# A change to a kernel

A Trainium2 kernel in raw Bass. Each change is traced through the code before it is run; then its result is given, and at the end why.

## The inputs

From the reference program:

~~~python
D_MODEL = 1024
BATCH = 1
SEQ = 512
DEPTH = 2
DEC_BATCH = 8
DEC_SEQ = 4
PAST_LEN = 2048
PAGE_SIZE = 128
N_EVEN = (DEPTH + 1) // 2
N_ODD = DEPTH // 2
HEAD_DIM = 64
A_HEADS = 8
A_KV_HEADS = 2
A_GROUP = A_HEADS // A_KV_HEADS
A_Q_W = A_HEADS * HEAD_DIM
A_KV_W = A_KV_HEADS * HEAD_DIM
WINDOW = 128
N_BUCKETS = 32
MAX_DISTANCE = 128
SG_GROUPS = 4
SG_GROUP_DIM = 128
SG_WIDTH = SG_GROUPS * SG_GROUP_DIM
CHUNK = 128
IN_EVEN = A_Q_W + 2 * A_KV_W + 2 * SG_WIDTH
MIX_EVEN = A_Q_W + SG_WIDTH
C_WIDTH = 512
CONV_WIDTH = 3
MLA_HEADS = 8
NOPE_DIM = 64
ROPE_DIM = 32
V_DIM = 64
Q_LORA = 768
KV_LORA = 256
ROPE_THETA = 10000.0
MLA_BLOCK = 128
IN_ODD = 3 * C_WIDTH + Q_LORA + KV_LORA + ROPE_DIM
MIX_ODD = C_WIDTH + MLA_HEADS * V_DIM
D_FF = 2816
EPS = 1e-6
NEG = -1e30
kernel_name = 'hybrid_swa_sgu_conv_mla_decoder_step'
~~~

The reference program's inputs, by name, type and shape:

~~~text
x_prompt: float32 [1, 512, 1024]
x_sample: float32 [8, 4, 1024]
cache_swa_k: float32 [1, 8, 128, 2, 64]
cache_swa_v: float32 [1, 8, 128, 2, 64]
state_conv: float32 [1, 8, 2, 512]
cache_mla_ckv: float32 [1, 160, 128, 256]
cache_mla_kpe: float32 [1, 160, 128, 32]
page_table: int32 [8, 16]
rel_bias: float32 [32, 8]
ffn1_norm: float32 [2, 1024]
ffn1_w_gate: float32 [2, 1024, 2816]
ffn1_w_up: float32 [2, 1024, 2816]
ffn1_w_down: float32 [2, 2816, 1024]
mix_norm: float32 [2, 1024]
ffn2_norm: float32 [2, 1024]
ffn2_w_gate: float32 [2, 1024, 2816]
ffn2_w_up: float32 [2, 1024, 2816]
ffn2_w_down: float32 [2, 2816, 1024]
even_w_in: float32 [1, 1024, 1792]
even_w_out: float32 [1, 1024, 1024]
attn_sinks: float32 [1, 8]
sgu_ln_g: float32 [1, 512]
sgu_ln_b: float32 [1, 512]
sgu_w: float32 [1, 4, 128, 128]
sgu_b: float32 [1, 4, 128]
odd_w_in: float32 [1, 1024, 2592]
odd_w_out: float32 [1, 1024, 1024]
conv_w: float32 [1, 3, 512]
mla_q_norm: float32 [1, 768]
mla_w_uq: float32 [1, 768, 768]
mla_kv_norm: float32 [1, 256]
mla_w_uk: float32 [1, 256, 8, 64]
mla_w_uv: float32 [1, 256, 8, 64]
final_norm: float32 [1024]
~~~

## The kernel

This version passes the check below. Parts that the changes do not touch are left out, as marked.

~~~python
from contextlib import ExitStack
import numpy as np
import concourse.bass as bass
from concourse import mybir
F32 = mybir.dt.float32
F32R = mybir.dt.float32r
I32 = mybir.dt.int32
ACT = mybir.ActivationFunctionType
ALU = mybir.AluOpType
AX = mybir.AxisListType.X
P = 128
D = 1024
SEQ = 512
DB, DS = 8, 4
NS = DB * DS
T = SEQ + NS
TH = T // 2
DT = D // P
# ... lines 19 to 25 left out
GROUP = 4
WIN = 128
# ... lines 28 to 51 left out
EVEN_IN = 14
K_TILE, V_TILE, Q_TILE, U_TILE = 4, 5, 6, 10
UNITS = ((1, 0), (2, 0), (0, None), (1, 1), (2, 1), ("sample", None), (3, 0), (3, 1))
SAMPLE = 5
FIRST_UNIT = 8
ODD_IN = 3 * CT + QT + KT + 1
# ... lines 58 to 72 left out
def decoder_step(nc, d):
    ctx = ExitStack()
    with ctx:
# ... lines 76 to 97 left out
        gate = place("gate", [P, T])
# ... lines 99 to 105 left out
        ident = place("ident", [P, P])
# ... lines 107 to 120 left out
        mix_hi = put("mix_hi", [P, DT, T], F32R)
        mix_lo = put("mix_lo", [P, DT, T], F32R)
# ... lines 123 to 125 left out
        v_cache = put("v_cache", [P, DB, P])
# ... lines 127 to 163 left out
        v_new = put("v_new", [DS, DB, P])
        prob_s = at("prob_s", [P, 2, WIN + DS], F32, rms.manual_sbuf_range[0])
        o_s = put("o_s", [P, 2, P])
        prob_st = put("prob_st", [P, 2, P])
        prob_st2 = put("prob_st2", [DS, 2, P])
# ... lines 169 to 225 left out
        for s, t in enumerate((mix_hi, mix_lo)):
# ... lines 227 to 241 left out
        ps = ctx.enter_context(nc.psum_tensor("ps", [P, 8, 512], F32))
# ... lines 243 to 289 left out
        mix_done = sem("mix_done")
# ... lines 291 to 307 left out
        swa_biased = sem("swa_biased")
# ... lines 309 to 311 left out
        swa_turned = sem("swa_turned")
        swa_copied = sem("swa_copied")
# ... lines 314 to 363 left out
        def unit_heads(k):
            n, pair = UNITS[k]
            if k == SAMPLE:
                return range(2)
            return range(HEADS) if n == 0 else range(GROUP * pair, GROUP * (pair + 1))
        def unit_view(k, t3d):
            return t3d[:].rearrange("p h (a k) -> p (h a) k", a=2) if UNITS[k][0] == 0 else t3d[:]
# ... lines 371 to 373 left out
        S_EVEN, S_ODD = START["even"], START["odd"]
        EVEN_OUT, ODD_UQ = S_EVEN + EVEN_IN, S_ODD + ODD_IN
        ODD_OUT = ODD_UQ + HEADS
        LAST_G, LAST_U = S_EVEN + SGT, S_EVEN + 2 * SGT
# ... lines 378 to 384 stand in the diff
        SWA_TILES, SGU_TILES = list(range(GROUP)), list(range(GROUP, DT))
        CONV_TILES, MLA_TILES = list(range(CT)), list(range(CT, DT))
        TURN_ORDER = [(j, i) for j in range(BLOCKS) for i in range(j, BLOCKS)]
# ... lines 388 to 457 left out
        def _(sp):
# ... lines 459 to 474 left out
            def load_matrix(start, w, first=0, end=None):
                for t in range(first, w.shape[0] if end is None else end):
# ... lines 477 to 483 left out
            sp.dma_start(d["o_kc"], d["k_nat"][:, DS:WIN]).then_inc(copied, 16)
            sp.dma_start(d["o_vc"], d["v_nat"][:, DS:WIN]).then_inc(copied, 16)
            load_matrix(EVEN_OUT, d["even_out"])
# ... lines 487 to 509 left out
        def _(pe):
            def panel(n, slot, rhs_hi, rhs_lo, tiles, wait_input=None, m=P, begin=True, end=True, token_halves=(0, 1), stop=None, first=False):
                if begin:
                    if not first:
                        pe.wait_ge(w_lo_done, n + 1)
                    if not (isinstance(n, int) and n < 2):
                        pe.wait_ge(acc_read, n - 1)
                for t in tiles:
                    if wait_input is not None:
                        wait_input(t)
                    hi, lo = w_hi[slot][:, t * m:(t + 1) * m], w_lo[slot][:, t * m:(t + 1) * m]
                    for w, r, one in ((hi, rhs_hi, 0), (hi, rhs_lo, 1), (lo, rhs_hi, 2)):
                        for a in token_halves:
                            last = pe.matmul(acc[slot][0:m, a, 0:TH], w, r[:, t, a * TH:(a + 1) * TH],
                                             start=(begin and t == tiles[0] and one == 0),
                                             stop=((end if stop is None else stop) and t == tiles[-1] and one == 2))
                if end:
                    last.then_inc(panel_done, 1)
# ... lines 528 to 539 left out
            def ffn(start, f, norm):
                for c in range(CHUNKS):
# ... lines 542 to 544 left out
                    if c == 0:
# ... lines 546 to 551 left out
                        panel(n0, n0 % 2, hx_hi, hx_lo, range(DT), split_input, first=(f == 0))
                        if f:
                            stats(sumsq_steps(norm))
                        panel(n0 + 1, (n0 + 1) % 2, hx_hi, hx_lo, range(DT))
# ... lines 556 to 559 left out
                    with pe.Fori(i0, FT) as i:
                        for s in range(2):
                            panel(n0 + 2 * i + s, (n0 + s) % 2, hx_hi, hx_lo, range(DT))
# ... lines 563 to 567 left out
                    panel(n1, n1 % 2, hid_hi, hid_lo, range(FT), hidden)
                    panel(n1 + 1, (n1 + 1) % 2, hid_hi, hid_lo, range(FT))
                    with pe.Fori(1, DT // 2) as i:
                        for s in range(2):
                            panel(n1 + 2 * i + s, (n1 + s) % 2, hid_hi, hid_lo, range(FT))
            def mixer_out_begin(start, tiles, pieces, which=(0, 1)):
                pe.wait_ge(mix_done, pieces)
                for t in which:
                    panel(start + t, (start + t) % 2, mix_hi, mix_lo, tiles, end=False)
            def mixer_out(start, early, late, pieces, token_halves=(0, 1)):
                pe.wait_ge(mix_done, pieces)
                for t in range(2):
                    panel(start + t, (start + t) % 2, mix_hi, mix_lo, late, begin=False, token_halves=token_halves)
                for t in range(2, DT):
                    panel(start + t, (start + t) % 2, mix_hi, mix_lo, early + late)
# ... lines 583 to 585 left out
            def turn_g(tt):
                rows = P if tt < BLOCKS else NS
                if tt == 0:
                    pe.wait_ge(gelu_done, SGT)
                    pe.wait_ge(rms_done, stat(1))
                if tt == 2:
                    pe.wait_ge(shift_done, 2)
                if tt >= 4:
                    pe.wait_ge(v_ln_read, tt - 3)
                for g in range(SGT):
                    last = pe.transpose(ps[0:rows, 4 + tt % 4, g * P:(g + 1) * P], pre[:, g, tt * P:tt * P + rows], ident[:])
                last.then_inc(g_turned, 1)
            def gate_matmul(g):
                b0 = 2 * (g % 2)
                if g == 0:
                    pe.wait_ge(acc_read, EVEN_OUT - 1)
                    pe.wait_ge(v_ln_done, 5)
                if g == 1:
                    pe.wait_ge(v_tok_done, 2)
                if g >= 2:
                    pe.wait_ge(mix_ready, g - 1)
                for c in range(BLOCKS):
                    pe.matmul(ps[:, b0, c * P:(c + 1) * P], v_ln[:, c, g * P:(g + 1) * P], sgu_w[:, g, :], start=True, stop=True)
                pe.matmul(ps[:, b0 + 1, 0:NS], v_ln[0:NS, 4, g * P:(g + 1) * P], sgu_ws[:, g, :], start=True, stop=True)\
                  .then_inc(gate_sum, 1)
# ... lines 611 to 620 left out
            def turn_v():
                pe.wait_ge(acc_read, S_EVEN + V_TILE + 1)
                pe.wait_ge(v_ln_read, 3)
                for n in range(BLOCKS):
                    last = pe.transpose(ps[:, 6, n * P:(n + 1) * P], pre[:, V_TILE, n * P:(n + 1) * P], ident[:])
                last.then_inc(v_turned, 1)
            def turn_v_new():
                pe.wait_ge(acc_read, EVEN_OUT)
                for b in range(DB):
                    last = pe.transpose(ps[0:DS, 2 + b // 4, (b % 4) * P:(b % 4 + 1) * P],
                                        pre[:, V_TILE, SEQ + b * DS:SEQ + (b + 1) * DS], ident[:])
                last.then_inc(v_turned, 1)
            def unit_score(k):
                n = UNITS[k][0]
                if k + FIRST_UNIT < EVEN_IN:
                    pe.wait_ge(acc_read, S_EVEN + FIRST_UNIT + k)
                if k == 0:
                    pe.wait_ge(v_ln_read, 5)
# ... lines 639 to 645 stand in the diff
                    for b in range(DB):
                        r = NS * (b % 4)
                        pe.matmul(ps[r:r + NS, 4 + b // 4, 0:WIN], q_bd[:, b, :], k_cache[:, b, :], start=True, stop=True)
                        last = pe.matmul(ps[r:r + NS, 4 + b // 4, WIN:WIN + DS], q_bd[:, b, :],
                                         pre[:, K_TILE, SEQ + b * DS:SEQ + (b + 1) * DS], start=True, stop=True)
                else:
                    keys_from = max(n - 1, 0) * WIN
                    wide = (n + 1) * WIN - keys_from
                    for i in range(len(unit_heads(k))):
                        if n == 0:
                            r, tile = HD * (i // GROUP), Q_TILE + i % GROUP
                        else:
                            r, tile = HD * (i // 2), Q_TILE + 2 * UNITS[k][1] + i % 2
                        at0 = 4 * 512 + i * wide
                        last = pe.matmul(ps_flat[:, at0:at0 + wide], pre[r:r + HD, tile, n * WIN:(n + 1) * WIN],
                                         pre[r:r + HD, K_TILE, keys_from:(n + 1) * WIN], start=True, stop=True)
                last.then_inc(swa_scored, 1)
# ... lines 663 to 669 stand in the diff
                for part in range(2):
                    if k == SAMPLE:
                        for g in range(2):
# ... lines 673 to 679 stand in the diff
                            src = p[:, part * GROUP + i, :] if n == 0 else p[:, i, part * WIN:(part + 1) * WIN]
                            last = pe.transpose(ps[:, 6 - part, i * WIN:(i + 1) * WIN], src, ident[:])
                    last.then_inc(swa_turned, 1)
            def unit_values(k):
                n, pair = UNITS[k]
                pe.wait_ge(swa_copied, 2 * (k + 1))
# ... lines 686 to 696 stand in the diff
                                         prob_t_of(k)[:, kv, :, :], start=True, stop=True)
                else:
                    for part in range(2):
                        for kv in range(2):
                            last = pe.matmul(ps[kv * HD:(kv + 1) * HD, 7, pair * 2 * WIN:(pair + 1) * 2 * WIN],
                                             v_tok[:, n - 1 + part, kv * HD:(kv + 1) * HD],
                                             prob_t_of(k)[:, part, 2 * kv:2 * kv + 2, :], start=(part == 0), stop=(part == 1))
                last.then_inc(swa_out, 1)
            def turn_sample():
                pe.wait_ge(o_s_copied, 1)
                for g in range(2):
                    last = pe.transpose(ps[:, 7, (2 + g) * P:(3 + g) * P], o_s[:, g, :], ident[:])
                last.then_inc(o_s_turned, 1)
            def even_out_begin(t):
                n = EVEN_OUT + t
                pe.wait_ge(mix_done, even_piece("gate", 3) + 1)
                panel(n, n % 2, mix_hi, mix_lo, SGU_TILES, end=False)
                panel(n, n % 2, mix_hi, mix_lo, SWA_TILES, begin=False, end=False, token_halves=(0,), stop=True)
            def even():
                def split_input(t):
                    pe.wait_ge(hx_done, DT + t + 1)
                for t in range(EVEN_IN):
                    n = S_EVEN + t
                    k = t - FIRST_UNIT
                    if k < 0:
# ... lines 722 to 730 stand in the diff
                    if t == 0:
                        stats(sumsq_steps(1))
                        pe.wait_ge(even_landed, EVEN_LOADS)
                    if t == 1:
# ... lines 735 to 739 left out
                        turn_g(2)
                        turn_g(3)
                    if t == SGT + 2:
                        turn_g(4)
# ... lines 744 to 765 stand in the diff
                    pe.wait_ge(kf_done, 2 * p - 1)
                for c in range(KT):
                    last = pe.matmul(ps[:, 4 + p % 2, :], w_uk[:, c, p * P:(p + 1) * P], ckv[:, c, 0:SEQ],
                                     start=(c == 0), stop=(c == KT - 1))
                last.then_inc(kf_ready, 1)
# ... lines 771 to 779 left out
            def mla_score(h, first=0, end=BLOCKS):
# ... lines 781 to 784 left out
                for k in range(first, end):
# ... lines 786 to 790 left out
            def mla_turn(h, k):
# ... lines 792 to 797 left out
                for n, (j, i) in enumerate(TURN_ORDER[4 * k:4 * k + 4]):
                    last = pe.transpose(ps[:, 3, n * P:(n + 1) * P], p_mla[:, i * (i + 1) // 2 + j, :], ident[:])
                last.then_inc(mla_turned, 1)
            def mla_values(h):
                if h == 0:
                    pe.wait_ge(vm_done, BLOCKS)
                if h >= 2:
                    pe.wait_ge(mix_done, MLA_PIECE + h - 1)
# ... lines 806 to 818 left out
            def absorb_turn():
                pe.wait_ge(absorb_copied, 2)
                for g in range(2):
                    for j in range(2):
                        pe.transpose(ps[0:QK, 3, (2 * j + g) * P:(2 * j + g + 1) * P], qt[:, g, j * QK:(j + 1) * QK], ident[:])
                    pe.transpose(ps[0:NOPE, 6, g * P:(g + 1) * P], qt[:, g, 2 * QK:KV_LORA], ident[:])
                    for c in range(KT):
                        last = pe.transpose(ps[:, 7, (2 * c + g) * P:(2 * c + g + 1) * P], qt[:, g, c * P:(c + 1) * P], ident[:])
                last.then_inc(qa_ready, 1)
            def turn_new():
                pe.wait_ge(qa_done, 1)
                for c in range(KT):
                    last = pe.transpose(ps[0:NS, 6, c * P:(c + 1) * P], ckv[:, c, SEQ:T], ident[:])
# ... lines 832 to 840 left out
            def turn_new_probs():
                pe.wait_ge(new_exp, GROUPS)
                for g in range(GROUPS):
                    last = pe.transpose(ps[0:NS, 7, g * P:(g + 1) * P], p_n[:, g, :], ident[:])
# ... lines 845 to 867 left out
            def turn_row(r):
# ... lines 869 to 875 left out
                for k in range(4):
                    last = pe.transpose(ps[:, 6, k * P:(k + 1) * P], p_s[:, k * PAGE:(k + 1) * PAGE], ident[:])
# ... lines 878 to 888 left out
            def turn_latents(g):
                pe.wait_ge(o_tok_done, g + 1)
                pe.wait_ge(s_copied, min(ROWS * (g + 1) + 1, ALL_ROWS))
                for c in range(KT):
                    last = pe.transpose(ps[:, 6, c * P:(c + 1) * P], o_acc[g][:, c * P:(c + 1) * P], ident[:])
                last.then_inc(o_turned, 1)
            def out_begin(t):
                n = ODD_OUT + t
                pe.wait_ge(mix_done, MLA_PIECE + HEADS)
                panel(n, n % 2, mix_hi, mix_lo, CONV_TILES, end=False)
                panel(n, n % 2, mix_hi, mix_lo, MLA_TILES, begin=False, end=False, token_halves=(0,), stop=True)
# ... lines 900 to 932 left out
            def odd():
                def split_input(t):
                    pe.wait_ge(hx_done, 4 * DT + t + 1)
                for t in range(ODD_IN):
                    n = S_ODD + t
                    panel(n, n % 2, hx_hi, hx_lo, range(DT), split_input if t == 0 else None)
# ... lines 939 to 943 left out
                for h in range(HEADS):
# ... lines 945 to 947 left out
                    panel(n, n % 2, cq_hi, cq_lo, range(QT), split_cq if h == 0 else None)
# ... lines 949 to 973 left out
                mixer_out(ODD_OUT, CONV_TILES, MLA_TILES, EVEN_PIECES + ODD_PIECES, token_halves=(1,))
# ... lines 975 to 982 left out
        def _(act):
            def split_hi(n, slot, cols):
# ... lines 985 to 987 left out
                act.activation(w_hi[slot][:, 0:cols], raw[slot][:, 0:cols], ACT.Copy).then_inc(w_hi_done, 1)
# ... lines 989 to 997 left out
            def input_hi(norm, m):
                act.activation(tile_of(hx_hi, m), tile_of(x, m), ACT.Copy, scale=gains[:, norm, bass.ds(m, 1)])\
                   .then_inc(hx_hi_done, 1)
            def first_tile():
# ... lines 1002 to 1006 left out
                act.activation(halves(gate[:]), acc_of(0), ACT.Copy).then_inc(acc_read, 1)
# ... lines 1008 to 1012 left out
                act.activation(halves(up[:]), acc_of(1), ACT.Copy).then_inc(acc_read, 1)
                act.wait_ge(first_scaled, 1)
                act.activation(silu[:], gate[:], ACT.Silu).then_inc(silu_done, 1)
                act.wait_ge(prod_ready, 1)
                act.activation(hid_hi[:, 0, :], prod[:], ACT.Copy).then_inc(hid_hi_done, 1)
            def ffn(start, f, norm):
                for c in range(CHUNKS):
                    n0 = start + c * (2 * FT + DT)
                    h0 = (f * CHUNKS + c) * FT
                    def tile(i, cols):
                        split_hi(n0 + 2 * i + 2, n0 % 2, cols)
                        act.wait_ge(acc_read, n0 + 2 * i + 1)
                        act.activation(silu[:], gate[:], ACT.Silu).then_inc(silu_done, 1)
                        split_hi(n0 + 2 * i + 3, (n0 + 1) % 2, cols)
                        act.wait_ge(prod_ready, h0 + i + 1)
                        act.activation(tile_of(hid_hi, i), prod[:], ACT.Copy).then_inc(hid_hi_done, 1)
# ... lines 1029 to 1049 left out
            def mixer_out(start, norm):
                for m in range(DT):
                    split_next(start + m)
                    act.wait_ge(acc_read, start + m + 1)
                    input_hi(norm + 1, m)
            def mix_upper(out, src, ready, count):
                act.wait_ge(ready, count)
                act.activation(out, src, ACT.Copy).then_inc(mix_hi_done, 1)
            def unit_exps(k):
                c0 = unit_cols(k).start
                act.wait_ge(swa_max, k + 1)
                if k == SAMPLE:
                    rows = [prob_s[:, g, :] for g in range(2)]
                else:
                    rows = [unit_view(k, prob[k % 2])[:, i, :] for i in range(len(unit_heads(k)))]
                for i, p in enumerate(rows):
                    act.activation(p, p, ACT.Exp, bias=nmax[:, c0 + i:c0 + i + 1], accum_out=rsum[:, c0 + i:c0 + i + 1])
                act.activation(esink[:, c0:c0 + len(rows)], dsink[:, c0:c0 + len(rows)], ACT.Exp).then_inc(swa_exp, 1)
            def unit_copies(k):
                if k >= 2:
                    act.wait_ge(swa_out, k - 1)
                for part in range(2):
                    act.wait_ge(swa_turned, 2 * k + part + 1)
                    if k != SAMPLE:
                        act.activation(prob_t_of(k)[:, part, :, :].rearrange("p h q -> p (h q)"), ps[:, 6 - part, :], ACT.Copy).then_inc(swa_copied, 1)
# ... lines 1075 to 1081 stand in the diff
                    act.wait_ge(o_s_turned, 1)
                    for kv in range(2):
                        r = kv * HD
                        last = act.activation(mix_hi[r:r + HD, 0:GROUP, SEQ:T].rearrange("p h (b t) -> p b h t", b=DB),
                                              ps[r:r + HD, 7, 2 * P:4 * P].rearrange("p (b g h t) -> p b g h t", b=DB, g=2, h=GROUP)[:, :, kv],
                                              ACT.Copy)
                    last.then_inc(mix_hi_done, 1)
                else:
                    tiles = slice(0, GROUP) if n == 0 else slice(2 * pair, 2 * pair + 2)
                    mix_upper(mix_hi[:, tiles, n * WIN:(n + 1) * WIN],
                              ps[:, 7, tiles.start * WIN:tiles.stop * WIN].rearrange("p (h q) -> p h q", q=WIN), swa_out, k + 1)
            def copy_sample():
                act.wait_ge(swa_out, SAMPLE + 1)
                act.activation(o_s[:].rearrange("p g c -> p (g c)"), ps[:, 7, 0:2 * P], ACT.Copy).then_inc(o_s_copied, 1)
# ... lines 1096 to 1098 left out
            def gate_upper(g):
                mix_upper(mix_hi[:, GROUP + g, :], (up if g % 2 else prod)[:], mix_ready, g + 1)
            def even():
                for t in range(EVEN_IN):
# ... lines 1103 to 1112 left out
                    if t == 1:
                        act.wait_ge(shift_ready, 1)
                        act.activation(shift[:].rearrange("p g t -> p (g t)"), ps[:, 6, :], ACT.Copy).then_inc(shift_done, 1)
                        act.activation(shift_s[:].rearrange("p g t -> p (g t)"), ps[:, 7, 0:SGT * NS], ACT.Copy).then_inc(shift_done, 1)
                    if t == SGT + 3:
                        act.wait_ge(v_turned, 1)
                        act.activation(v_tok[:].rearrange("p n c -> p (n c)"), ps[:, 6, :], ACT.Copy).then_inc(v_tok_done, 1)
                    k = t - FIRST_UNIT + 1
                    if k >= 2:
                        unit_copies(k - 2)
# ... lines 1123 to 1127 left out
                    if 2 <= k < EVEN_IN - FIRST_UNIT:
                        unit_upper(k - 2)
                    if 0 <= k < EVEN_IN - FIRST_UNIT:
                        unit_exps(k)
# ... lines 1132 to 1150 stand in the diff
                    n = S_ODD + t
                    if t == 0:
                        root(stat(4), D)
                    if n == CKV0 + 1:
                        root(stat(4) + 1, Q_LORA)
                    split_next(n)
                    if t < 3 * CT and t % 3 == 2:
                        mix_upper(mix_hi[:, t // 3, :], prod[:], mix_ready, SGT + t // 3 + 1)
                    if CQ0 <= n < CKV0:
                        c = n - CQ0
                        act.wait_ge(acc_read, n + 1)
                        act.activation(cq_hi[:, c, :], (prod if c % 2 else silu)[:], ACT.Copy, scale=q_gain[:, c:c + 1]).then_inc(cq_hi_done, 1)
                for h in range(HEADS):
# ... lines 1164 to 1166 left out
                    if h == 1:
                        act.wait_ge(kpe_done, 1)
                        for hh in range(HEADS):
                            last = act.activation(kf[NOPE:QK, hh, :], kpe[NOPE:QK, 0:SEQ], ACT.Copy)
                        last.then_inc(kf_done, 1)
                for h in range(HEADS):
                    act.wait_ge(kf_ready, h // 2 + 1)
                    r = NOPE * (h % 2)
                    act.activation(kf[0:NOPE, h, :], ps[r:r + NOPE, 4 + h // 2 % 2, :], ACT.Copy).then_inc(kf_done, 1)
                def values_of(j):
                    act.wait_ge(vm_ready, j + 1)
                    act.activation(v_mla[:, j, :], ps[:, j % 3, :], ACT.Copy).then_inc(vm_done, 1)
# ... lines 1179 to 1184 left out
                def row_copy(r):
# ... lines 1186 to 1191 left out
                    act.activation(p_st[:].rearrange("p j r -> p (j r)"), ps[:, 6, :], ACT.Copy).then_inc(s_copied, 1)
# ... lines 1193 to 1205 left out
                act.activation(ckv_new[:], ps[0:NS, 6, 0:KV_LORA], ACT.Copy).then_inc(new_copied, 1)
# ... lines 1207 to 1214 left out
                act.activation(p_st2[:].rearrange("p g r -> p (g r)"), ps[0:NS, 7, 0:GROUPS * P], ACT.Copy).then_inc(new_copied, 1)
# ... lines 1216 to 1218 left out
                for h in range(HEADS):
# ... lines 1220 to 1222 left out
                    for c in range(3):
                        act.wait_ge(mla_turned, 3 * h + c + 1)
                        n = min(4, len(TURN_ORDER) - 4 * c)
                        act.activation(p_mla_t[:, 4 * c:4 * c + n, :].rearrange("p s q -> p (s q)"), ps[:, 3, 0:n * P], ACT.Copy)\
# ... lines 1227 to 1232 left out
                    mix_upper(mix_hi[r:r + VD, CT + h // 2, 0:SEQ], ps[r:r + VD, 4, :], mla_out, h + 1)
# ... lines 1234 to 1238 left out
                mix_upper(mix_hi[:, CT:2 * CT, SEQ:T], ps[:, 4, 0:CT * NS].rearrange("p (h t) -> p h t", h=CT), s_out, 1)
                mixer_out(ODD_OUT, 4)
# ... lines 1241 to 1245 left out
            act.activation(w_hi[0][:, 0:FIRST], raw[0][:, 0:FIRST], ACT.Copy).then_inc(first_hi, 1)
            act.wait_ge(gains_landed, 16)
            for t in range(DT):
                wait_x(act, t)
                input_hi(0, t)
                if t == 1:
                    act.wait_ge(raw_landed[0], 16)
                    act.activation(w_hi[0][:, FIRST:DT * P], raw[0][:, FIRST:DT * P], ACT.Copy).then_inc(w_hi_done, 1)
# ... lines 1254 to 1262 left out
        def _(dve):
# ... lines 1264 to 1291 left out
            def mix_lower(piece, out, src, hi):
                dve.wait_ge(mix_hi_done, piece + 1)
                dve.tensor_tensor(out, src, hi.bitcast(F32), ALU.subtract).then_inc(mix_done, 1)
            def first_tile():
# ... lines 1296 to 1312 left out
                dve.tensor_tensor(gate[:], gate[:], rinv[:], ALU.mult).then_inc(first_scaled, 1)
# ... lines 1314 to 1318 left out
            def ffn(start, f, norm):
                for c in range(CHUNKS):
                    n0 = start + c * (2 * FT + DT)
                    h0 = (f * CHUNKS + c) * FT
                    def tile(i, cols):
                        dve.wait_ge(panel_done, n0 + 2 * i + 1)
                        dve.tensor_tensor(halves(gate[:]), acc_of(n0 % 2), halves(rinv[:]), ALU.mult).then_inc(acc_read, 1)
# ... lines 1326 to 1359 left out
            def mixer_out(start, norm):
                for m in range(DT):
                    add_to_x(start + m, (start + m) % 2, m, 1.0)
                    split_next(start + m)
                    input_lo(norm + 1, m)
            def turned_g(tt):
                rows = P if tt < BLOCKS else NS
                dve.wait_ge(g_turned, tt + 1)
                dve.tensor_copy(v_ln[0:rows, tt, :], ps[0:rows, 4 + tt % 4, :]).then_inc(v_ln_read, 1)
                dve.wait_ge(v_ln_read, tt + 1)
                link(dve.bn_stats(ln_st[0:rows, :], v_ln[0:rows, tt, :]))
                stats_of = dve.bn_aggr(ln_mv[0:rows, tt, :], ln_st[0:rows, :])
                if tt == BLOCKS:
# ... lines 1373 to 1375 left out
            def normed_g(tt):
                rows = P if tt < BLOCKS else NS
                v = v_ln[0:rows, tt, :]
                dve.tensor_scalar(v, v, ln_mv[0:rows, tt, 0:1], ln_r[0:rows, tt:tt + 1], ALU.subtract, ALU.mult).then_inc(v_ln_done, 1)
            def gated(g):
# ... lines 1381 to 1383 left out
                if g >= 2:
                    dve.wait_ge(mix_done, even_piece("gate", g - 2) + 1)
# ... lines 1386 to 1394 left out
            def gated_lower(g):
                mix_lower(even_piece("gate", g), mix_lo[:, GROUP + g, :], (up if g % 2 else prod)[:], mix_hi[:, GROUP + g, :])
            def unit_in(k):
                n, pair = UNITS[k]
                if k >= 2:
                    dve.wait_ge(swa_turned, 2 * (k - 1))
                dve.wait_ge(swa_scored, k + 1)
                if k == SAMPLE:
                    cols = unit_cols(k, 2)
                    for g in range(2):
                        last = dve.scalar_tensor_tensor(out=prob_s[:, g, :], in0=ps[:, 4 + g, 0:WIN + DS], scalar=SWA_SCALE, in1=bias_s[:],
                                                        op0=ALU.mult, op1=ALU.add)
                    last.then_inc(swa_biased, 1)
                    dve.wait_ge(swa_biased, k + 1)
                    link(dve.tensor_reduce(smax[:, cols], prob_s[:], AX, ALU.max))
                    link(dve.tensor_scalar(smax[:, cols], smax[:, cols], sink_s[:, 0:1], None, ALU.max))
                    link(dve.tensor_scalar(nmax[:, cols], smax[:, cols], -1.0, None, ALU.mult))
                    dve.tensor_scalar(dsink[:, cols], nmax[:, cols], sink_s[:, 0:1], None, ALU.add).then_inc(swa_max, 1)
                else:
                    cols = unit_cols(k)
                    p = unit_view(k, prob[k % 2])
                    scores = ps_flat[:, 4 * 512:6 * 512].rearrange("p (h k) -> p h k", h=len(unit_heads(k)))
                    if n == 0:
                        sinks = sink[:, HEADS:2 * HEADS]
                        for two in range(HEADS // 2):
                            to = slice(GROUP * (two % 2) + 2 * (two // 2), GROUP * (two % 2) + 2 * (two // 2) + 2)
                            last = dve.scalar_tensor_tensor(out=p[:, to, :], in0=scores[:, to, :], scalar=SWA_SCALE,
                                                            in1=bias[:, 2 * two:2 * two + 2, WIN:2 * WIN], op0=ALU.mult, op1=ALU.add)
                    else:
                        heads = slice(unit_heads(k).start, unit_heads(k).stop)
                        sinks = sink[:, heads]
                        last = dve.scalar_tensor_tensor(out=p, in0=scores, scalar=SWA_SCALE, in1=bias[:, heads, :], op0=ALU.mult, op1=ALU.add)
                    last.then_inc(swa_biased, 1)
                    dve.wait_ge(swa_biased, k + 1)
                    link(dve.tensor_reduce(smax[:, cols], p, AX, ALU.max))
                    link(dve.tensor_tensor(smax[:, cols], smax[:, cols], sinks, ALU.max))
                    dve.tensor_scalar(nmax[:, cols], smax[:, cols], -1.0, None, ALU.mult)
                    dve.tensor_tensor(dsink[:, cols], sinks, smax[:, cols], ALU.subtract).then_inc(swa_max, 1)
            def unit_out(k):
                c0 = unit_cols(k).start
                if k == SAMPLE:
                    rows = [prob_s[:, g, :] for g in range(2)]
                else:
                    rows = [unit_view(k, prob[k % 2])[:, i, :] for i in range(len(unit_heads(k)))]
                cols = unit_cols(k, len(rows))
                dve.wait_ge(swa_exp, k + 1)
                link(dve.tensor_tensor(rsum[:, cols], rsum[:, cols], esink[:, cols], ALU.add))
                link(dve.reciprocal(rden[:, cols], rsum[:, cols]))
                for i, p in enumerate(rows):
                    last = dve.tensor_scalar(p, p, rden[:, c0 + i:c0 + i + 1], None, ALU.mult)
                last.then_inc(swa_prob, 1)
            def unit_lower(k):
                n, pair = UNITS[k]
                if k == SAMPLE:
                    dve.wait_ge(mix_hi_done, even_piece("unit", k) + 1)
                    for kv in range(2):
                        r = kv * HD
                        last = dve.tensor_tensor(mix_lo[r:r + HD, 0:GROUP, SEQ:T].rearrange("p h (b t) -> p b h t", b=DB),
                                                 ps[r:r + HD, 7, 2 * P:4 * P].rearrange("p (b g h t) -> p b g h t", b=DB, g=2, h=GROUP)[:, :, kv],
                                                 mix_hi[r:r + HD, 0:GROUP, SEQ:T].bitcast(F32).rearrange("p h (b t) -> p b h t", b=DB), ALU.subtract)
                    last.then_inc(mix_done, 1)
                else:
                    tiles = slice(0, GROUP) if n == 0 else slice(2 * pair, 2 * pair + 2)
                    mix_lower(even_piece("unit", k), mix_lo[:, tiles, n * WIN:(n + 1) * WIN],
                              ps[:, 7, tiles.start * WIN:tiles.stop * WIN].rearrange("p (h q) -> p h q", q=WIN),
                              mix_hi[:, tiles, n * WIN:(n + 1) * WIN])
            def even():
                for t in range(EVEN_IN):
# ... lines 1463 to 1468 left out
                    if 1 <= k < EVEN_IN - FIRST_UNIT:
                        unit_out(k - 1)
# ... lines 1471 to 1479 left out
                    if t == SGT + 2:
                        turned_g(4)
                    if t == SGT + 3:
# ... lines 1483 to 1492 stand in the diff
                        for kv in range(2):
                            r = kv * HD
                            last = dve.tensor_copy(
                                q_bd[r:r + HD, :, kv * GROUP * DS:(kv + 1) * GROUP * DS].rearrange("p b (h t) -> p b h t", h=GROUP),
# ... lines 1497 to 1518 stand in the diff
                out = prod[:, 0:SEQ]
                out_s = prod[:, SEQ:T].rearrange("p (b s) -> p b s", b=DB)
                link(dve.tensor_scalar(out, conv_z[:, t, 0:SEQ], conv_w[:, 0, t:t + 1], None, ALU.mult))
                link(dve.tensor_scalar(out_s, zs[:, :, 0:DS], conv_w[:, 0, t:t + 1], None, ALU.mult))
                for j in range(1, 3):
                    link(dve.scalar_tensor_tensor(out=out, in0=conv_z[:, t, j:j + SEQ], scalar=conv_w[:, j, t:t + 1], in1=out,
                                                  op0=ALU.mult, op1=ALU.add))
                    link(dve.scalar_tensor_tensor(out=out_s, in0=zs[:, :, j:j + DS], scalar=conv_w[:, j, t:t + 1], in1=out_s,
# ... lines 1527 to 1565 left out
            def mla_lower(h):
                r = VD * (h % 2)
                mix_lower(MLA_PIECE + h, mix_lo[r:r + VD, CT + h // 2, 0:SEQ], ps[r:r + VD, 4, :], mix_hi[r:r + VD, CT + h // 2, 0:SEQ])
# ... lines 1569 to 1606 left out
            def odd():
                for t in range(ODD_IN):
# ... lines 1609 to 1615 left out
                    if t < 3 * CT:
                        scaled(n, (gate, up, silu)[t % 3][:], rinv[:])
                        split_next(n)
                        dve.wait_ge(acc_read, n + 1)
                        if t % 3 == 1:
                            link(dve.tensor_tensor(conv_z[:, t // 3, 2:SEQ + 2], gate[:, 0:SEQ], up[:, 0:SEQ], ALU.mult))
                            link(dve.tensor_tensor(conv_zs[:, t // 3, :, 2:DS + 2], gate[:, SEQ:T].rearrange("p (b s) -> p b s", b=DB),
                                                   up[:, SEQ:T].rearrange("p (b s) -> p b s", b=DB), ALU.mult))
                        if t % 3 == 2:
                            convolve(t // 3)
                            mix_lower(CONV_PIECE + t // 3, mix_lo[:, t // 3, :], prod[:], mix_hi[:, t // 3, :])
# ... lines 1627 to 1637 left out
                    else:
                        if n == KPE:
                            invert(stat(4) + 1, gate)
# ... lines 1641 to 1647 left out
                for h in range(HEADS):
                    n = ODD_UQ + h
                    if h == 0:
                        link(dve.tensor_tensor(sin[QK:P, :], sin[QK:P, :], gate[QK:P, :], ALU.mult))
                        link(dve.tensor_tensor(gate[NOPE:QK, :], gate[NOPE:QK, :], cos[NOPE:QK, :], ALU.mult))
# ... lines 1653 to 1657 left out
                    dve.tensor_tensor(halves(qf[0:QK, h, :]), acc_of(n % 2, QK), halves(gate[0:QK, :]), ALU.mult)
# ... lines 1659 to 1735 left out
        def _(pool):
# ... lines 1737 to 1805 left out
            pool.wait_ge(acc_read, EVEN_OUT)
# ... lines 1807 to 1812 left out
            pool.wait_ge(mix_done, EVEN_PIECES)
# ... lines 1814 to 1973 left out
~~~

## The check

Each version is built for the chip and then run in the instruction-level simulator with its race detector on. The run must end, and the outputs must be finite and agree with the reference within bounds. A version can fail by a data race, a semaphore race, a deadlock, NaN or inf, wrong values, a read of memory that it has not written, or a refusal by the build. The simulator fills memory that was never written with NaN and refuses most reads of bytes that still belong to an earlier tile.

## Change 1, to the kernel above

~~~diff
--- before.py
+++ after.py
@@ -378,7 +378,7 @@
         CQ0, CKV0, KPE = S_ODD + 3 * CT, S_ODD + 3 * CT + QT, S_ODD + 3 * CT + QT + KT
         EVEN_PIECES = len(UNITS) + SGT
         ODD_PIECES = CT + HEADS + 1
-        EVEN_ORDER = ("unit0", "unit1", "unit2", "unit3", "unit4", "gate0", "gate1", "unit5", "gate2", "gate3", "unit6", "unit7")
+        EVEN_ORDER = ("unit0", "unit1", "unit2", "unit3", "unit4", "gate0", "unit5", "gate1", "unit6", "gate2", "unit7", "gate3")
         def even_piece(kind, i):
             return EVEN_ORDER.index(f"{kind}{i}")
         CONV_PIECE, MLA_PIECE, MLA_S_PIECE = EVEN_PIECES, EVEN_PIECES + CT, EVEN_PIECES + CT + HEADS
@@ -639,7 +639,7 @@
                 else:
                     pe.wait_ge(swa_biased, k)
                 if k >= 2:
-                    pe.wait_ge(swa_copied, 2 * (k - 1))
+                    pe.wait_ge(swa_copied, 2 * (k - 2 if k - 2 == SAMPLE else k - 1))
                 if k == SAMPLE:
                     pe.wait_ge(q_bd_ready, 1)
                     pe.wait_ge(cache_landed, 32)
@@ -663,7 +663,8 @@
             def unit_turn(k):
                 n = UNITS[k][0]
                 pe.wait_ge(swa_prob, k + 1)
-                pe.wait_ge(swa_biased, min(k + 2, len(UNITS)))
+                if k != SAMPLE:
+                    pe.wait_ge(swa_biased, min(k + 2, len(UNITS)))
                 pe.wait_ge(swa_copied, 2 * k)
                 if k == 0:
                     pe.wait_ge(v_tok_done, 1)
@@ -673,7 +674,7 @@
                             if part == 0:
                                 last = pe.transpose(ps[:, 6, g * P:(g + 1) * P], prob_s[:, g, 0:WIN], ident[:])
                             else:
-                                last = pe.transpose(ps[0:DS, 5, g * P:(g + 1) * P], prob_s[:, g, WIN:WIN + DS], ident[:])
+                                last = pe.transpose(ps[0:DS, 6, (2 + g) * P:(3 + g) * P], prob_s[:, g, WIN:WIN + DS], ident[:])
                     else:
                         p = unit_view(k, prob[k % 2])
                         for i in range(GROUP):
@@ -686,11 +687,15 @@
                 if k:
                     pe.wait_ge(mix_done, even_piece("unit", k - 1) + 1)
                 if k == SAMPLE:
-                    for b in range(DB):
-                        g, r = b // 4, NS * (b % 4)
-                        out = ps[r:r + NS, 7, g * P:(g + 1) * P]
-                        pe.matmul(out, prob_st[:, g, r:r + NS], v_cache[:, b, :], start=True, stop=False)
-                        last = pe.matmul(out, prob_st2[:, g, r:r + NS], v_new[:, b, :], start=False, stop=True)
+                    for g in range(2):
+                        for cached in (True, False):
+                            for b in range(4 * g, 4 * g + 4):
+                                r = NS * (b % 4)
+                                out = ps[r:r + NS, 7, g * P:(g + 1) * P]
+                                if cached:
+                                    pe.matmul(out, prob_st[:, g, r:r + NS], v_cache[:, b, :], start=True, stop=False)
+                                else:
+                                    last = pe.matmul(out, prob_st2[:, g, r:r + NS], v_new[:, b, :], start=False, stop=True)
                 elif n == 0:
                     for kv in range(2):
                         last = pe.matmul(ps[kv * HD:(kv + 1) * HD, 7, :], v_tok[:, 0, kv * HD:(kv + 1) * HD],
@@ -722,9 +727,9 @@
                         panel(n, n % 2, hx_hi, hx_lo, range(DT), split_input if t == 0 else None)
                     else:
                         panel(n, n % 2, hx_hi, hx_lo, range(DT // 2), end=False)
+                        unit_score(k)
                         if k >= 2:
                             unit_values(k - 2)
-                        unit_score(k)
                         panel(n, n % 2, hx_hi, hx_lo, range(DT // 2, DT), begin=False)
                         if k >= 1:
                             unit_turn(k - 1)
@@ -744,22 +749,22 @@
                     if t == SGT + 3:
                         turn_v()
                 gate_matmul(0)
+                unit_score(6)
+                unit_values(4)
                 turn_v_new()
-                unit_values(4)
-                unit_score(6)
-                gate_matmul(1)
                 unit_turn(SAMPLE)
                 unit_score(7)
+                gate_matmul(1)
                 unit_values(SAMPLE)
-                gate_matmul(2)
                 unit_turn(6)
                 turn_sample()
+                gate_matmul(2)
+                unit_turn(7)
+                unit_values(6)
                 gate_matmul(3)
-                unit_turn(7)
+                unit_values(7)
                 even_out_begin(0)
-                unit_values(6)
                 even_out_begin(1)
-                unit_values(7)
                 mixer_out(EVEN_OUT, SGU_TILES, SWA_TILES, EVEN_PIECES, token_halves=(1,))
             def nope_keys(p):
                 if p >= 2:
@@ -1075,7 +1080,7 @@
                     elif part == 0:
                         act.activation(prob_st[:].rearrange("p g r -> p (g r)"), ps[:, 6, 0:2 * P], ACT.Copy).then_inc(swa_copied, 1)
                     else:
-                        act.activation(prob_st2[:].rearrange("p g r -> p (g r)"), ps[0:DS, 5, 0:2 * P], ACT.Copy).then_inc(swa_copied, 1)
+                        act.activation(prob_st2[:].rearrange("p g r -> p (g r)"), ps[0:DS, 6, 2 * P:4 * P], ACT.Copy).then_inc(swa_copied, 1)
             def unit_upper(k):
                 n, pair = UNITS[k]
                 if k == SAMPLE:
@@ -1132,19 +1137,19 @@
                 act.wait_ge(v_turned, 2)
                 act.activation(v_new[:].rearrange("p (a b) c -> p a (b c)", a=2), ps[0:DS, 2:4, :], ACT.Copy).then_inc(v_tok_done, 1)
                 unit_upper(4)
-                gate_upper(0)
                 unit_copies(SAMPLE)
                 unit_exps(6)
+                unit_exps(7)
+                copy_sample()
+                unit_copies(6)
+                gate_upper(0)
+                unit_upper(SAMPLE)
+                unit_copies(7)
                 gate_upper(1)
-                copy_sample()
-                unit_exps(7)
-                unit_upper(SAMPLE)
+                unit_upper(6)
                 gate_upper(2)
-                unit_copies(6)
+                unit_upper(7)
                 gate_upper(3)
-                unit_copies(7)
-                unit_upper(6)
-                unit_upper(7)
                 mixer_out(EVEN_OUT, 1)
             def odd():
                 for t in range(ODD_IN):
@@ -1483,10 +1488,14 @@
                         dve.wait_ge(ln_sd_done, 1)
                         link(dve.reciprocal(ln_r[:, 0:4], ln_sd[:, 0:4]))
                         link(dve.reciprocal(ln_r[0:NS, 4:5], ln_sd[0:NS, 4:5]))
-                        for tt in range(5):
-                            normed_g(tt)
                     if 0 <= k < EVEN_IN - FIRST_UNIT:
                         unit_in(k)
+                    if k == 0:
+                        normed_g(0)
+                        normed_g(1)
+                    if k == 1:
+                        for tt in range(2, 5):
+                            normed_g(tt)
                     if 2 <= k < EVEN_IN - FIRST_UNIT:
                         unit_lower(k - 2)
                     if t == Q_TILE + GROUP:
@@ -1497,22 +1506,22 @@
                                 pre[r:r + HD, Q_TILE:Q_TILE + GROUP, SEQ:T].rearrange("p h (b t) -> p b h t", b=DB))
                         last.then_inc(q_bd_ready, 1)
                 unit_out(SAMPLE)
+                unit_in(6)
+                unit_lower(4)
+                unit_in(7)
+                unit_out(6)
                 gated(0)
-                unit_in(6)
+                unit_out(7)
                 gated(1)
-                unit_lower(4)
                 gated_lower(0)
-                unit_out(6)
-                unit_in(7)
+                unit_lower(SAMPLE)
                 gated(2)
                 gated_lower(1)
-                unit_lower(SAMPLE)
-                unit_out(7)
+                unit_lower(6)
                 gated(3)
                 gated_lower(2)
+                unit_lower(7)
                 gated_lower(3)
-                unit_lower(6)
-                unit_lower(7)
                 mixer_out(EVEN_OUT, 1)
             def convolve(t):
                 zs = conv_zs[:, t]
~~~

### Trace

1. Hunks in order.
 - EVEN_ORDER: piece numbers become unit5=6, gate1=7, unit6=8, gate2=9, unit7=10, gate3=11.
 - unit_score: the `swa_copied` wait for k=7 drops from 12 to 10.
 - unit_turn: the sample unit loses its `swa_biased` wait, and its part 1 moves from bank 5 to bank 6, columns 256 to 511, partitions 0 to 3.
 - unit_values: the sample matmuls are regrouped in bank 7.
 - PE loop: score(k) now precedes values(k-2). The PE tail is reordered.
 - ACT: the `prob_st2` copy reads bank 6, and the tail is reordered.
 - DVE: `normed_g` moves after `unit_in` and is spread over k=0 and k=1. The tail is reordered.

2. Do piece numbers match both producers? ACT tail: upper4, gate0, upper5, gate1, upper6, gate2, upper7, gate3. DVE tail: lower4, gl0, lower5, gl1, lower6, gl2, lower7, gl3. Both give pieces 4 to 11 in EVEN_ORDER. `mix_lower` waits for piece+1, so the numbering holds.

3. Score(7) with `swa_copied` >= 10. Scores fill banks 4 and 5. Units 0 to 4 have been copied at 10, which includes unit 4's part 1 in bank 5. The sample no longer writes bank 5. Unit 6's scores were read before `swa_biased` reaches 7, which score(7) also waits for. Banks 4 and 5 are free.

4. The sample turn without `swa_biased` >= 7. It writes bank 6 only, so unit 6's scores in banks 4 and 5 are untouched. Its source `prob_s` is ready at `swa_prob` >= 6. Bank 6 was last read by unit 4's copy, covered by `pe.wait_ge(swa_copied, 2 * k)` = 10. Entry to the turn is safe.

5. Inside the sample turn, the two parts follow one another. Part 0 issues transposes into `ps[:, 6, 0:128]` and `ps[:, 6, 128:256]`, then `last.then_inc(swa_turned, 1)` takes the semaphore from 10 to 11. Part 1 at once issues transposes into `ps[0:DS, 6, 256:384]` and `ps[0:DS, 6, 384:512]`, then reaches 12. No wait stands between the parts, because all waits are ahead of `for part in range(2)`.

 What does ACT do at 11? In `unit_copies(5)`, `act.wait_ge(swa_turned, 2 * k + part + 1)` is 11 for part 0, and then the copy to `prob_st` reads `ps[:, 6, 0:2 * P]` on all 128 partitions. The wait for 12 comes only after that copy is issued. So ACT reads bank 6, quadrant 0, while PE may write bank 6, quadrant 0.

 Do separate columns save it? By bytes, 0 to 255 and 256 to 511 are disjoint. The PSUM page of the Trainium skill states that a TensorE write and a ScalarE read in one bank and quadrant collide, disjoint columns included, and that nothing arbitrates. Before the change part 1 lay in bank 5; ordinary units still use `6 - part`, two banks.

6. Could ACT be late on every schedule? ACT reaches copies(5) after the v_new copy and `unit_upper(4)`. Those depend on turn_v_new and values(4), which PE issues before the turn. PE itself may wait on `swa_prob` 6 from DVE. ACT can therefore be parked on 11 when part 0 ends. No semaphore forces PE's part 1 to end before the copy starts, or to start after it ends. The pair is unordered.

7. Sample values. For g=0, four `start=True` matmuls go to quadrants 0, 32, 64, 96 of bank 7, and then four accumulating ones follow. Each start clears only its own quadrant. The g=1 starts clear g=0's bits after g=0 is complete. The sums survive, with the same operands per b as before.

8. Loop reorder, k=2: score(2) needs `swa_biased` 2 (unit_in(1)) and `swa_copied` 2 (copies(0)). Neither needs values(0). Values(0) then lets upper(0) and lower(0) run. At k=5, score(5) needs `swa_copied` 8 and q_bd, filled at t=10; values(3) follows. No cycle is seen. DVE's k definition is left out, but the printed bounds do not make PE's loop wait on `v_ln_done`; on PE only gate_matmul(0) wants 5, and all five increments come from the loop. `ln_r` is formed at t=7, ahead of the k=0 calls if k is 0 there.

9. Tail deadlock check.
 - PE: gate0, score6 (biased 6, copied 10), values4 (mix_done 4), turn_v_new, turn5 (swa_prob 6 from the first DVE call), score7 (biased 7), gate1 (`v_tok_done` 2), values5 (copied 12, mix_done 5).
 - DVE in(6) and lower(4) run, and in(7) needs turned 12 and scored 8, both issued. ACT exps(6) and exps(7) then follow.
 - turn6 needs swa_prob 7, biased 8, copied 12. turn_sample needs copy_sample, which ACT has before copies(6). gate2 needs `mix_ready` 1 from gated(0). turn7 needs swa_prob 8 and copied 14.
 - values6 needs mix_done 7, from gl0 and lower5, reached through ACT gate_upper(0) and unit_upper(5). gate3 needs `mix_ready` 2. values7 needs copied 16 and mix_done 9; gated(2) has gate_sum 3, then gl1 and lower6 follow.
 - even_out_begin waits for 12 pieces, and gated(3) has gate_sum 4. It ends.

10. Banks 2 and 3: turn_v_new writes them, ACT copies and raises `v_tok_done` to 2, and gate_matmul(1) waits for that. Bank 7: values6 waits for lower5's piece, so the sample's turned outputs are read first. Both close.

11. Weighing. Piece order, wait counts, accumulation and tail progress all hold. The fault left is step 5: PE's part 1 transposes and ACT's part 0 copy share bank 6, quadrant 0, with nothing between them. Values would probably stay right because the bytes are disjoint, so the fault shows only as a bank conflict. The residual doubt is whether the detector reports by bank or only by bytes. The forecast is a data race in the form of a PSUM bank conflict.

Verdict before the run: it fails with a data race (chance of passing: 32 in 100).

### Result

The version failed with a data race.

~~~text
PsumBankConflict: PSUM bank conflict (core 0): Activation READ(ps) and the earlier PE WRITE(ps) both use PSUM bank 6, partitions 0-31, and nothing orders them: the earlier instruction is PE instruction #4004 and engine Activation is only synchronized with PE instructions through #4002.
Prior Instruction I-4527 :  PE Matmult out=[dt.float32@ps_set+3456:[[4096, 4], [1, 128]]] in=[dt.float32@ident_68_set:[[128, 128], [1, 128]], dt.float32@prob_s_112_set+260:[[264, 128], [1, 4]]] start_tensor_calc=True stop_tensor_calc=True is_transpose=True tile_size=(128, 32) tile_position=(0, 0)  update:S[swa_turned]++1
Current Instruction I-10723 : ACT Activation wait:S[swa_turned]>=11 out=[dt.float32@prob_st_114_set:[[256, 128], [1, 256]]] in=[dt.float32@ps_set+3072:[[4096, 128], [1, 256]], 0, 1, 0] func=ActivationFunctionType.Copy  update:S[swa_copied]++1
~~~

## Trying a fix

Step 5 found it: PE #4004 is the sample's part 1 transpose at `swa_turned` 12, while the Activation copy waits only for 11, covering PE through #4002. Both use bank 6, partitions 0-31. That copy has to wait for both parts.

~~~diff
--- before.py
+++ after.py
@@ -1075,5 +1075,5 @@
                     act.wait_ge(swa_out, k - 1)
                 for part in range(2):
-                    act.wait_ge(swa_turned, 2 * k + part + 1)
+                    act.wait_ge(swa_turned, 2 * k + (2 if k == SAMPLE else part + 1))
                     if k != SAMPLE:
                         act.activation(prob_t_of(k)[:, part, :, :].rearrange("p h q -> p (h q)"), ps[:, 6 - part, :], ACT.Copy).then_inc(swa_copied, 1)
~~~

Both sample copies now wait for 12, so every transpose of the sample turn ends before ACT reads bank 6. PE has no wait between the parts, so no cycle arises, and `unit_turn(6)` still waits for `swa_copied` 12 before it rewrites the bank. The first increment of unit 6 is therefore ordered behind both waits. The remaining risk is a second fault in the reordered tails or the moved `normed_g` calls; the printed waits close there. Chance of passing: 84 in 100.

The patched version passed the check.

The run confirms that with both sample copies waiting for 12 the check passes; the patched version was not run on a chip. It cures the fault and gives up one overlap: ACT's copy into `prob_st` can no longer run beside part 1's transposes. In one bank that overlap was the fault. The try's "That copy has to wait for both parts" is too strict: a PE wait for `swa_copied` 11 between the two parts would order the pair as well (not run). The forecast's "the printed waits close there" goes too far: parts of `gated` and of the loops are left out.

## Why change 1 failed

The rule that decides the case is in the message and in the PSUM page of the Trainium skill: engines have to be ordered by bank and quadrant, not by byte. That page measured a TensorE write against a ScalarE read raising the collision even at disjoint columns, with status 1004 and mostly wrong data for the reader, so a chip run in which the two overlap would be harmed (not run). Before the change, part 1's place in bank 5 kept the two apart.

The trace in hindsight. The forecast was right, by the true cause: step 5 found it. Two statements are false.

Step 3: "The sample no longer writes bank 5". Only its turn left; its scores still go to `4 + b // 4`, banks 4 and 5. The conclusion holds, since the `swa_biased` 7 that score(7) waits for comes after DVE's read of the sample's scores.

Step 11: "Values would probably stay right because the bytes are disjoint". The PSUM page reports that accesses at disjoint columns collide too, and that colliding readers mostly get wrong data.

The counts in steps 2, 4 and 10 hold. The result settles step 11's doubt: the detector goes by bank and partitions. Step 8 left DVE's k and the `ln_r` timing partly to left-out lines, and step 9 counts on waits and increments in `gated` that are partly left out. The patched version's pass agrees with step 9's finding that the tails end.

To carry over. When a PE write moves into a PSUM bank that another engine reads after an earlier semaphore count, check that the reader's wait covers every write PE may still have in flight in that bank and quadrant, or that PE's write waits for the read, even where the columns differ.
